# A change to a kernel

A Trainium2 kernel in Tile. Each change is traced through the code before it is run; then its result is given, and at the end why.

## The inputs

From the reference program:

~~~python
D_MODEL = 1024
BATCH = 1
SEQ = 256
DEPTH = 2
CTX_LEN = 256
GRID_W = 64
HEAD_DIM = 64
N_Q_HEADS = 4
N_KV_HEADS = 2
Q_PER_KV = N_Q_HEADS // N_KV_HEADS
Q_W = N_Q_HEADS * HEAD_DIM
KV_W = N_KV_HEADS * HEAD_DIM
FOURIER_GROUPS = 4
FOURIER_GROUP_W = 64
F_W = FOURIER_GROUPS * FOURIER_GROUP_W
N_BRANCH = 4
BRANCH_W = 256
IN_W = 3 * (Q_W + 2 * KV_W) + F_W + N_BRANCH * D_MODEL
Q_BLOCK = 128
WINDOW = 128
NA_KH_MAX = 8
NA_KW = 16
ROPE_THETA = 10000.0
N_EXPERTS = 16
EXPERT_FF = 1024
EC_CAPACITY = 2
N_MOD = 6
DN_ALPHA = (2 * DEPTH) ** 0.25
DN_BETA = (8 * DEPTH) ** -0.25
LN_EPS = 1e-6
RMS_EPS = 1e-6
NEG_INF = -1e30
kernel_name = "hybrid_gated_mixers_ec_moe_dit"
_drawn_inputs = setup_inputs
def setup_inputs(seed: int = 0) -> dict:
    key = jax.random.key(seed)
    ks = jax.random.split(key, 22)
    L, D, E, F = DEPTH, D_MODEL, N_EXPERTS, EXPERT_FF
    def nrm(k, shape, s):
        return jax.random.normal(k, shape, jnp.float32) * s
    return {
        "x": nrm(ks[0], (BATCH, SEQ, D), 1.0),
        "c": nrm(ks[1], (BATCH, D), 1.0),
        "ctx": nrm(ks[2], (BATCH, CTX_LEN, D), 1.0),
        "c_ctx": nrm(ks[3], (D,), 1.0),
        "w_mod": nrm(ks[4], (L, D, N_MOD * D), 0.5 * D ** -0.5),
        "b_mod": nrm(ks[5], (L, N_MOD * D), 0.02),
        "w_in": nrm(ks[6], (L, D, IN_W), D ** -0.5),
        "qk_gain": 1.0 + nrm(ks[7], (L, 2, HEAD_DIM), 0.1),
        "sink_logit": nrm(ks[8], (L, N_Q_HEADS), 0.5),
        "na_rpb": nrm(ks[9], (L, N_Q_HEADS, 2 * NA_KH_MAX - 1, 2 * NA_KW - 1), 0.5),
        "w_branch": nrm(ks[10], (L, N_BRANCH, BRANCH_W, D), DN_BETA * BRANCH_W ** -0.5),
        "w_out": nrm(ks[11], (L, D, D), DN_BETA * D ** -0.5),
        "ln1_g": 1.0 + nrm(ks[12], (L, D), 0.1),
        "ln1_b": nrm(ks[13], (L, D), 0.02),
        "w_router": nrm(ks[14], (L, D, E), D ** -0.5),
        "w_gate": nrm(ks[15], (L, E, D, F), D ** -0.5),
        "w_up": nrm(ks[16], (L, E, D, F), D ** -0.5),
        "w_down": nrm(ks[17], (L, E, F, D), DN_BETA * F ** -0.5),
        "ln2_g": 1.0 + nrm(ks[18], (L, D), 0.1),
        "ln2_b": nrm(ks[19], (L, D), 0.02),
    }
def setup_inputs(seed=0):
    import zlib
    import numpy as np
    out = dict(_drawn_inputs(seed))
    spreads = {}
    factors = {'ctx': 8.0,
     'c_ctx': 4.642,
     'b_mod': 8.0,
     'qk_gain': 8.0,
     'sink_logit': 171.72,
     'na_rpb': 8.0}
    for name, (base, spread) in spreads.items():
        noise = np.random.default_rng([zlib.crc32(name.encode()), seed]).standard_normal(out[name].shape)
        drawn = base * np.exp(spread * noise) if base else spread * noise
        out[name] = __import__('jax').numpy.asarray(drawn.astype(out[name].dtype))
    for name, factor in factors.items():
        out[name] = (out[name] * factor).astype(out[name].dtype)
    return out
~~~

## The kernel

This version passes the check below. Parts that the changes do not touch are left out, as marked.

~~~python
import math
from collections import deque
from contextlib import ExitStack
import concourse.bass as bass
import concourse.tile as tile
from concourse import mybir
from concourse._compat import with_exitstack
F32 = mybir.dt.float32
F32R = mybir.dt.float32r
AF = mybir.ActivationFunctionType
OP = mybir.AluOpType
AX = mybir.AxisListType.X
PSUM = bass.MemoryType.PSUM
D = 1024
S = 256
L = 2
NE = 16
CAP = 32
FF = 1024
NA = 2 * 8 - 1
NB = 2 * 16 - 1
ALPHA = (2 * L) ** 0.25
EPS = 1e-6
GATE0 = 1792
MIX = {"a": (0, 512), "f": (512, 256), "c": (768, 512), "d": (1280, 512)}
BR = {"a": 0, "f": 1, "c": 2, "d": 3}
# ... lines 27 to 33 stand in the diff
def constants():
    import numpy as np
    f4 = np.float32
    p = np.arange(128)
    blocks = {}
    tok = np.arange(S)
# ... lines 40 to 42 left out
    ch = np.arange(64)
# ... lines 44 to 50 left out
    blocks["cc"], blocks["sc"] = cc, sc
    inv = f4(10000.0) ** (-np.arange(0, 32, 2, dtype=f4) / f4(32))
    cos, sin = np.zeros((S, 64)), np.zeros((S, 64))
    for half, pos in enumerate((tok // 64, tok % 64)):
        a = (pos.astype(f4)[:, None] * inv).astype(np.float64)
        cos[:, half * 32:half * 32 + 32] = np.concatenate([np.cos(a), np.cos(a)], 1)
# ... lines 57 to 64 stand in the diff
    ok = (kc[None, :] >= c0[:128, None]) & (kc[None, :] < c0[:128, None] + 16)
    blocks["nam"] = np.where(ok, 0.0, -1e30)
# ... lines 67 to 72 stand in the diff
    return out, np.eye(128, dtype=f4)
@with_exitstack
def trunk(ctx: ExitStack, tc: tile.TileContext, x, c, ctx_in, c_ctx, w_mod, b_mod, w_in, qk_gain,
          sink_logit, na_rpb, w_branch, w_out, ln1_g, ln1_b, w_router, w_gate, w_up, w_down,
          ln2_g, ln2_b, consts, ident_in, out):
    nc = tc.nc
    V, A, G, T = nc.vector, nc.scalar, nc.gpsimd, nc.tensor
    ctx.enter_context(tc.manual_schedule(engines={mybir.EngineType.SP, mybir.EngineType.Pool}))
# ... lines 81 to 87 stand in the diff
        return pool.tile(shape, dt, name="w8", tag="w8", bufs=N_W8)
    def b4(shape, dt=F32):
        return pool.tile(shape, dt, name="b4", tag="b4", bufs=N_B4)
    def t2(shape, dt=F32):
        return pool.tile(shape, dt, name="t2", tag="t2", bufs=N_T2)
    def st(shape, dt=F32):
        return pool.tile(shape, dt, name="st", tag="st", bufs=12)
    def ps_mm(shape=(128, 512)):
        return psum.tile(list(shape), F32, name="mm", tag="mm", bufs=4)
    def ps_t(shape=(128, 512)):
        return psum.tile(list(shape), F32, name="pt", tag="pt", bufs=2)
    def ps_s():
        return psum.tile([128, 2, 512], F32, name="ps", tag="ps", bufs=1)
    def bcast_row(ap, n):
        return bass.AP(tensor=ap.tensor, offset=ap.offset, ap=[[0, 128], [1, n]])
    ident = one.tile([128, 128], F32, name="ident")
    A.dma_start(ident, ident_in)
    csrc = one.tile([16, 128], F32, name="csrc")
    G.dma_start(csrc[0:8], c.rearrange("o (k p) -> (o k) p", p=128))
    G.dma_start(csrc[8:16], c_ctx.rearrange("(k p) -> k p", p=128))
    cst = one.tile([128, N_CONST], F32, name="cst")
    def const(n):
        a, b = CONST_COLS[n]
        return cst[:, a:b]
    cs_t = const("cs").rearrange("p (t n) -> p t n", t=2)
    cos_t = const("cos").rearrange("p (t n) -> p t n", t=2)
    sin_t = const("sin").rearrange("p (t n) -> p t n", t=2)
    win_t = const("win").rearrange("p (t n) -> p t n", t=2)
    ones = one.tile([128, 128], F32, name="ones")
    V.memset(ones, 1.0)
    neg_half = one.tile([128, 8], F32, name="nhalf")
# ... lines 119 to 128 stand in the diff
    V.memset(affp, 0.0)
# ... lines 130 to 141 stand in the diff
    def silu_c():
        e = t2([16, 128])
        A.activation(e, csrc, AF.Exp, scale=-1.0)
        V.tensor_scalar(e, e, 1.0, None, op0=OP.add)
        V.reciprocal(e, e)
        V.tensor_mul(e, e, csrc)
        p = ps_t([128, 2, 8])
# ... lines 149 to 155 stand in the diff
            def go(t, hf=hf):
                nc.sync.dma_start(t, w_mod[l, hf * 512:hf * 512 + 512, ch * 512:ch * 512 + 512]
# ... lines 158 to 183 stand in the diff
        return modT[l][:, 2 * m + kt // 4, kt % 4, j:j + 1]
    gbc = {}
    def g_bcast(l, m, j):
# ... lines 187 to 197 stand in the diff
        c0, n = MIX[m]
        res = []
        if m == "f":
            def go(t):
                nc.sync.dma_start(t, w_in[l, :, c0:c0 + n].rearrange("(k p) n -> p k n", p=128))
            return [(("in", l, m, 0), [128, 8, 256], go)]
        for hf in range(2):
# ... lines 205 to 209 left out
    def gate_raw(l, i, dp):
        c0 = GATE0 + i * D + dp * 256
# ... lines 212 to 223 left out
    def ex_raw(l, e, kind, q):
        w = {"g": w_gate, "u": w_up, "d": w_down}[kind]
        def go(t):
            nc.sync.dma_start(t, w[l, e, q * 256:q * 256 + 256, :].rearrange("(k p) n -> p k n", p=128))
        return (("ex", l, e, kind, q), [128, 2, D], go)
    events = []
    def ev(fn, raws=(), lead=None):
        events.append((fn, list(raws)))
    split_done = {}
    def split(key):
        src = RAW[key]
        shape = [128, src.shape[1], src.shape[2]]
        hi, lo = w8(shape, F32R), w8(shape, F32R)
        A.activation(hi, src, AF.Copy)
        V.tensor_tensor(lo, src, hi.bitcast(F32), op=OP.subtract)
        split_done[key] = (hi, lo)
    st_ = {}
    def layer(l):
        last = l == L - 1
        NT = 2 if last else 4
        NTOK = NT * 128
        hs = st_.get("h")
        loc = {}
# ... lines 247 to 249 left out
        def ut(kt):
# ... lines 251 to 257 left out
            A.activation(u[:, 256:512], p[:, 2:4].rearrange("p t n -> p (t n)"), AF.Identity,
                         scale=mod_scalar(l, 1, kt, 1), bias=mod_scalar(l, 0, kt, 1))
# ... lines 260 to 266 left out
        def small_loads():
            g6 = one.tile([128, 6, 64], F32, name="g6", tag="g6")
            gq = pool.tile([128, 2, 64], F32, name="gq", tag="gq")
            G.dma_start(gq, bass.AP(tensor=qk_gain.tensor, offset=qk_gain.offset + l * 128, ap=[[0, 128], [1, 128]]))
            V.tensor_copy(g6[:, 0:4], gq[:, 0:1].to_broadcast([128, 4, 64]))
            V.tensor_copy(g6[:, 4:6], gq[:, 1:2].to_broadcast([128, 2, 64]))
            loc["g6"] = g6
            snk = pool.tile([128, 2, 4], F32, name="snk", tag="snk")
            G.dma_start(snk[:, 0], bass.AP(tensor=sink_logit.tensor, offset=sink_logit.offset + l * 4, ap=[[0, 128], [1, 4]]))
            V.tensor_scalar(snk[:, 1], snk[:, 0], 8.0, None, op0=OP.mult)
            loc["snk"] = snk
            tz = one.tile([128, 4, 6, 64], F32, name="tz", tag="tz")
            for h2 in range(2):
                rz = b4([128, 2, 6, 64])
                for hf in range(2):
                    for q in range(2):
                        off = na_rpb.offset + (l * 4 + 2 * h2 + q) * NA * NB + (5 - hf) * NB - 48
                        G.dma_start(rz[hf * 64:hf * 64 + 64, q],
                                    bass.AP(tensor=na_rpb.tensor, offset=off, ap=[[1, 64], [NB, 6], [1, 64]]))
                for q in range(2):
                    p = ps_t([128, 384])
                    T.matmul(p, const("flip"), rz[:, q].rearrange("p s k -> p (s k)"), start=True, stop=True)
                    A.activation(tz[:, 2 * h2 + q].rearrange("p s k -> p (s k)"), p, AF.Copy, scale=8.0)
            loc["tz"] = tz
            wr = one.tile([128, 8, NE], F32, name="wr", tag="wr")
            G.dma_start(wr, w_router[l].rearrange("(k p) e -> p k e", p=128))
            loc["wr"] = wr
        acc = {}
        def proj_unit(m, kp):
            c0, n = MIX[m]
            nts = 4 if (not last or m != "f") else 2
            for t in range(nts):
                a = 256 if last and t >= 2 else 0
                if kp == 0:
                    acc[m, t] = ps_mm([128, n - a])
                p = acc[m, t]
                for kt in (2 * kp, 2 * kp + 1):
                    key = ("in", l, m, 0 if m == "f" else kt // 4)
# ... lines 305 to 310 left out
                if kp == 3:
                    if m == "f":
                        if t == 0:
                            loc["g"] = b4([128, 4, 256])
                        A.activation(loc["g"][:, t], p, AF.Copy)
                    else:
                        xt = t2([128, 512])
                        A.activation(xt[:, a:512], p, AF.Copy)
                        loc["x", m, t] = xt
        qk, vv = {}, {}
        def post_alloc(m):
            qk[m] = (b4([128, 2, 512]), b4([128, 2, 512]))
            vv[m] = pool.tile([128, 4, 128], F32, name="v", tag="v", bufs=2)
        def rope(dst, src, t, nh):
            b = t2([128, 6, 64])[:, 0:nh]
            cb = cos_t[:, t].unsqueeze(1).to_broadcast([128, nh, 64])
            s4 = src.rearrange("p h (f b d) -> p h f b d", f=2, b=2)
            b4_ = b.rearrange("p h (f b d) -> p h f b d", f=2, b=2)
            sn = sin_t[:, t].rearrange("p (f b d) -> p f b d", f=2, b=2)
# ... lines 330 to 334 left out
        def post_vec(m, t):
# ... lines 336 to 344 left out
            src = xv
            if m == "a":
# ... lines 347 to 355 left out
                src = xn
# ... lines 357 to 368 left out
        def post_tr(m, t):
# ... lines 370 to 375 left out
            if has_q:
                A.activation(qT[:, :, t * 128:t * 128 + 128], p[:, 0:2], AF.Copy)
            V.tensor_copy(kT[:, :, t * 128:t * 128 + 128], p[:, 2:4])
        br = {}
        def br_alloc(m):
            br[BR[m]] = b4([128, 2, 512])
        def scores(m, u):
            qT, kT = qk[m]
            s = ps_s()
            nm, rs = st([128, 8]), st([128, 8])
            P = b4([128, 2, 512])
            if u[0] == "lat":
                _, t, kv = u
                for hh in range(2):
                    q0 = hh * 64
                    T.matmul(s[:, hh], qT[q0:q0 + 64, kv, t * 128:t * 128 + 128], kT[q0:q0 + 64, kv, 0:512],
                             start=True, stop=True)
# ... lines 393 to 400 stand in the diff
                    V.tensor_tensor(s[:, :, 0:256], s[:, :, 0:256], tzv, op=OP.add)
                    s4 = s[:, :, 0:256].rearrange("p h (r k) -> p h r k", k=64)
                    V.tensor_tensor(s4, s4, const("nam").unsqueeze(1).unsqueeze(1).to_broadcast([128, 2, 4, 64]),
                                    op=OP.add)
                sv = s
                snk = loc["snk"][:, :, 2 * kv:2 * kv + 2]
            else:
                _, t = u
                for kv in range(2):
# ... lines 410 to 428 left out
            else:
                dst = nm[:, 0:ng] if ng == 2 else nm[:, 0:4].rearrange("p (h k) -> p h k", h=2)
# ... lines 431 to 435 left out
            if m == "c":
# ... lines 437 to 440 left out
                A.activation(es[:, 0:ng], es[:, 0:ng], AF.Exp)
                V.tensor_tensor(rs[:, 0:ng], rs[:, 0:ng], es[:, 0:ng], op=OP.add)
            V.reciprocal(rs[:, 0:ng], rs[:, 0:ng])
            for n, (hh, a, b, _h) in enumerate(groups):
                V.tensor_scalar(P[:, hh, a:b], P[:, hh, a:b], rs[:, n:n + 1], None, op0=OP.mult)
            loc["P", m, u] = P
        def p_tr(m, u):
            P = loc["P", m, u]
            if u[0] == "lat":
                pt = b4([128, 4, 2, 128])
                for a in range(2):
                    p = ps_t([128, 2, 2, 128])
                    for k2 in range(2):
                        kt = 2 * a + k2
                        for hh in range(2):
                            T.transpose(p[:, k2, hh], P[:, hh, kt * 128:kt * 128 + 128], ident)
                    dst = pt[:, 2 * a:2 * a + 2]
                    (A.activation(dst, p, AF.Copy) if a else V.tensor_copy(dst, p))
            else:
                pt = b4([128, 2, 2, 2, 128])
                for kt in range(2):
                    p = ps_t([128, 2, 2, 128])
                    for kv in range(2):
                        for hh in range(2):
                            a = kv * 256 + kt * 128
                            T.transpose(p[:, kv, hh], P[:, hh, a:a + 128], ident)
                    dst = pt[:, kt]
                    (A.activation(dst, p, AF.Copy) if kt else V.tensor_copy(dst, p))
            loc["pt", m, u] = pt
        def pv(m, u):
            pt = loc["pt", m, u]
            b = br[BR[m]]
            if u[0] == "lat":
                _, t, kv = u
# ... lines 475 to 480 left out
            else:
                _, t = u
# ... lines 483 to 510 left out
        mg = {}
        def gate_mm(i, dt):
# ... lines 513 to 520 left out
            loc["gp"] = p
        def prod_mm(i, dt):
            wb = RAW["wb", l, i]
            p = ps_mm([128, NTOK])
            for k in range(2):
                T.matmul(p, wb[:, k, dt * 128:dt * 128 + 128], br[i][:, k, 0:NTOK], start=k == 0, stop=k == 1)
# ... lines 527 to 541 stand in the diff
            hi, lo = w8([128, 4, 512], F32R), w8([128, 4, 512], F32R)
            loc["mh", hf], loc["ml", hf] = hi, lo
# ... lines 544 to 551 stand in the diff
                h = b4([128, D])
                src = (x[0] if t < 2 else ctx_in[0])
                nc.sync.dma_start(h, src[(t % 2) * 128:(t % 2) * 128 + 128, :])
                hs_.append(h)
            st_["h"] = hs_
        def ln_load(key, g_, b_):
            t = (b4([128, D]), b4([128, D]))
            G.dma_start(t[0], bcast_row(g_[l], D))
            G.dma_start(t[1], bcast_row(b_[l], D))
            loc[key] = t
        def y_mm(n, t):
            p = ps_mm()
            k = 0
            for kt in range(8):
                hi, lo = split_done["wo", l, n, kt // 4]
# ... lines 567 to 590 left out
        NS = NT // 2
        def router():
# ... lines 593 to 606 left out
            nm, e, sm = st([128, 4]), t2([128, 4, NE]), st([128, 4])
# ... lines 608 to 617 left out
        def choose():
# ... lines 619 to 629 left out
            for t in range(2):
                T.transpose(p[:, t], cur[:, t * 128:t * 128 + 128], ident[0:64, 0:64])
            mk = t2([128, 2, 64])
            V.tensor_copy(mk, p)
            p = ps_t([128, 2, 64])
            T.matmul(p[:, 0], const("tri"), mk[:, 0], start=True, stop=True)
            T.matmul(p[:, 1], ones, mk[:, 0], start=True, stop=False)
            T.matmul(p[:, 1], const("tri"), mk[:, 1], start=False, stop=True)
            V.tensor_tensor(mk, p, mk, op=OP.mult)
            W = 32 * NS
            oh = [b4([128, NE, W]) for _ in range(2)]
            for t in range(2):
                for s in range(NS):
                    V.tensor_tensor(oh[t][:, :, s * 32:s * 32 + 32],
                                    mk[:, t, s * 32:s * 32 + NE].unsqueeze(2).to_broadcast([128, NE, 32]),
                                    const("iota").unsqueeze(1).to_broadcast([128, NE, 32]), op=OP.is_equal)
# ... lines 646 to 652 stand in the diff
                    kt = 2 * k2 + q
                    for s in range(NS):
                        for t in range(2):
                            T.matmul(p[:, q, s], st_["h"][2 * s + t][:, kt * 128:kt * 128 + 128],
                                     loc["oh"][t][:, 4 * gr:4 * gr + 4, s * 32:s * 32 + 32],
                                     start=t == 0, stop=t == 1)
# ... lines 659 to 665 stand in the diff
                        else:
                            V.tensor_scalar(dst, p[:, q, s], mod_scalar(l, 4, kt, s), mod_scalar(l, 3, kt, s),
# ... lines 668 to 711 stand in the diff
                T.transpose(p[:, q], a[:, q * 128:q * 128 + 128], ident)
            hT = t2([128, 4, 128])
            A.activation(hT, p, AF.Copy)
            pd = ps_mm()
            for f in range(8):
                w = RAW["ex", l, e, "d", f // 2]
                fh, q = f // 4, f % 4
# ... lines 719 to 791 stand in the diff
            V.tensor_tensor(m, m, g, op=OP.mult)
            V.scalar_tensor_tensor(h, h, ALPHA, m, op0=OP.mult, op1=OP.add)
            bn = st([128, 2, 6])
            for n in range(2):
# ... lines 796 to 831 left out
        if l == 0:
            def start():
                silu_c()
                load_bias(0)
            ev(start)
            for ch in range(4):
                ev(lambda ch=ch: mod_mm(0, ch), mod_raw(0, ch))
                ev(lambda ch=ch: mod_tr(0, ch))
            ev(lambda: None, [(("cst",), None, lambda _: nc.sync.dma_start(cst, consts))])
        ev(small_loads)
        ev(ut_alloc)
        for kt in range(8):
            ev(lambda kt=kt: ut(kt))
        modq = deque()
        if l == 0:
            for ch in range(4, 12):
                modq.append((0, ch))
            for ch in range(12):
# ... lines 850 to 862 left out
        for m in ms:
            rs = in_raw(l, m)
            for r in rs:
                hf = r[0][3]
# ... lines 867 to 869 left out
        for n, (m, kp) in enumerate(seq):
            while nxt < len(keys) and seq.index(keys[nxt]) <= n + 1:
                r = order[keys[nxt]]
                split_ev(r[0], r)
                nxt += 1
            if kp == 0 and m != "f":
                ev(lambda m=m: post_alloc(m))
            ev(lambda m=m, kp=kp: proj_unit(m, kp))
            if kp == 3:
                if m == "f":
                    def al():
                        br_alloc("f")
                    f_(al)
                    for s in range(NS):
                        f_(lambda s=s: fourier_a(s))
                        f_(lambda s=s: fourier_b(s), mark=("br", 1) if s == NS - 1 else None)
                else:
                    for t in range(4):
                        ev(lambda m=m, t=t: post_vec(m, t))
                        f_(lambda m=m, t=t: post_tr(m, t))
                    attn_fill(m)
            run_fill(2)
            if modq and n % 2 == 1 and n > 1:
# ... lines 893 to 900 stand in the diff
        pend = [None]
        for n, (i, dp) in enumerate(tiles):
            if dp == 0:
                until(("br", i))
                ev(lambda: None, [wb_raw(l, i)])
            for d2 in range(2):
                dt = dp * 2 + d2
                def unit(i=i, dt=dt):
                    gate_mm(i, dt)
                    pp = prod_mm(i, dt)
# ... lines 911 to 916 left out
                ev(unit)
                run_fill(1 if len(fill) < 20 else 2)
            if modq and n % 1 == 0:
                for _ in range(2 if len(modq) > 16 - n else 1):
                    if not modq:
                        break
# ... lines 923 to 930 stand in the diff
            gate_post(*pend[0])
        if l == 0:
            ev(lambda: None, [(("hre",), None, lambda _: reload_h())])
        ev(last_gate)
        def prep():
            for j in range(NS):
# ... lines 937 to 940 left out
        for hf in range(2):
# ... lines 942 to 944 left out
        for n in range(2):
            for t in range(NT):
# ... lines 947 to 954 left out
                if n == 0 and t == NT - 1:
                    for hf in range(2):
                        split_ev(("wo", l, 1, hf), wo_raw(l, 1, hf))
        def y_last():
            y_post(*yp[0])
            ln_apply(yp[0][1], "ln1", loc["bn", yp[0][1]])
        ev(y_last)
        ev(router)
# ... lines 963 to 992 stand in the diff
    for t in range(4):
        h = b4([128, D])
        src = x[0] if t < 2 else ctx_in[0]
        nc.sync.dma_start(h, src[(t % 2) * 128:(t % 2) * 128 + 128, :])
        h0.append(h)
    st_["h"] = h0
    for l in range(L):
# ... lines 1000 to 1021 stand in the diff
_INS = ['x', 'c', 'ctx', 'c_ctx', 'w_mod', 'b_mod', 'w_in', 'qk_gain', 'sink_logit', 'na_rpb', 'w_branch',
        'w_out', 'ln1_g', 'ln1_b', 'w_router', 'w_gate', 'w_up', 'w_down', 'ln2_g', 'ln2_b']
_OUTS = [((1, 256, 1024), 'float32')]
def kernel(**inputs):
# ... lines 1026 to 1033 left out
    for name, a in [(n, _np.ascontiguousarray(inputs[n])) for n in _INS] + [("consts", tables), ("eye", eye)]:
        arrays[f"in_{name}_dram"] = a
        args.append(nc.dram_tensor(f"in_{name}_dram", a.shape, _mybir.dt.from_np(a.dtype), kind="ExternalInput").ap())
    for i, (shape, dtype) in enumerate(_OUTS):
        dt = _mybir.dt.from_np(_np.dtype(dtype))
        args.append(nc.dram_tensor(f"out_{i}_dram", shape, dt, kind="ExternalOutput").ap())
# ... lines 1040 to 1044 left out
~~~

## The check

Each version is built for the chip and then run in the instruction-level simulator with its race detector on. The run must end, and the outputs must be finite and agree with the reference within bounds. A version can fail by a data race, a semaphore race, a deadlock, NaN or inf, wrong values, a read of memory that it has not written, or a refusal by the build. The simulator fills memory that was never written with NaN and refuses most reads of bytes that still belong to an earlier tile. Tile gives a tile its slot at its first write; tiles of one tag take their slots in the order in which the code first writes them, while other ready work may be reordered; a deadlock over slots is found when the kernel is built.

## Change 1, to the kernel above

~~~diff
--- before.py
+++ after.py
@@ -27,7 +27,7 @@
 CONST_COLS = {}
 _o = 0
 for _n, _w in (("cs", 1024), ("cc", 128), ("sc", 128), ("cos", 128), ("sin", 128),
-               ("win", 512), ("nam", 64), ("tri", 128), ("flip", 128), ("iota", 32)):
+               ("win", 256), ("nam", 64), ("tri", 128), ("flip", 128), ("iota", 32), ("sel", 2)):
     CONST_COLS[_n] = (_o, _o + _w)
     _o += _w
 N_CONST = _o
@@ -57,8 +57,8 @@
         sin[:, half * 32:half * 32 + 32] = np.concatenate([-np.sin(a), np.sin(a)], 1)
     blocks["cos"] = cos.reshape(2, 128, 64).transpose(1, 0, 2).reshape(128, 128)
     blocks["sin"] = sin.reshape(2, 128, 64).transpose(1, 0, 2).reshape(128, 128)
-    win = np.where(np.abs(tok[:, None] - tok[None, :]) <= 128, 0.0, -1e30)
-    blocks["win"] = win.reshape(2, 128, S).transpose(1, 0, 2).reshape(128, 512)
+    lower = np.where(p[None, :] <= p[:, None], 0.0, -1e30)
+    blocks["win"] = np.concatenate([lower, lower.T], 1)
     col = tok % 64
     c0 = np.clip(col - 8, 0, 48)
     kc = np.arange(64)
@@ -67,6 +67,7 @@
     blocks["tri"] = (p[:, None] <= p[None, :]).astype(f4)
     blocks["flip"] = (p[:, None] // 64 * 64 + 63 - p[:, None] % 64 == p[None, :]).astype(f4)
     blocks["iota"] = np.broadcast_to(np.arange(1, 33), (128, 32))
+    blocks["sel"] = (p[:, None] % 32 == np.arange(2)[None, :]).astype(f4)
     out = np.empty((128, N_CONST), f4)
     for n, (a, b) in CONST_COLS.items():
         out[:, a:b] = blocks[n]
@@ -81,7 +82,7 @@
     one = ctx.enter_context(tc.tile_pool(name="one", bufs=1))
     pool = ctx.enter_context(tc.tile_pool(name="pool", bufs=1))
     psum = ctx.enter_context(tc.tile_pool(name="psum", bufs=1, space=PSUM))
-    N_RAW, N_W8, N_B4, N_T2 = 4, 8, 15, 8
+    N_RAW, N_W8, N_B4, N_T2 = 4, 8, 16, 8
     def raw_t(shape):
         return pool.tile(shape, F32, name="raw", tag="raw", bufs=N_RAW)
     def w8(shape, dt=F32):
@@ -119,10 +120,8 @@
     V.memset(neg_half, -0.5)
     c_st = one.tile([128, 8, 32], F32, name="c_st")
     V.memset(c_st, 0.0)
-    brow, bT, modT = [], [], []
+    bT, modT = [], []
     for l in range(L):
-        brow.append(one.tile([128, 4, 128], F32, name=f"brow{l}"))
-        V.memset(brow[l], 0.0)
         bT.append(one.tile([128, 48], F32, name=f"bT{l}"))
         modT.append(one.tile([128, 12, 4, 2], F32, name=f"modT{l}"))
     affp = one.tile([128, 2, 2, 32], F32, name="affp")
@@ -130,12 +129,6 @@
     def load_bias(l):
         bsrc = t2([48, 128])
         G.dma_start(bsrc, b_mod[l].rearrange("(k p) -> k p", p=128))
-        for j in range(2):
-            for n, c0 in enumerate((4, 10)):
-                for g in range(4):
-                    G.dma_start(brow[l][g * 32 + j:g * 32 + j + 1, 2 * n:2 * n + 2, :],
-                                bass.AP(tensor=b_mod.tensor, offset=b_mod.offset + l * 6 * D + c0 * 512 + g * 128,
-                                        ap=[[1, 1], [512, 2], [1, 128]]))
         p = ps_t([128, 48])
         T.transpose(p, bsrc, ident[0:48, 0:48])
         V.tensor_copy(bT[l], p)
@@ -149,7 +142,6 @@
         T.transpose(p.rearrange("p j k -> p (j k)"), e, ident[0:16, 0:16])
         V.tensor_copy(c_st[:, :, 0:2].rearrange("p k j -> p j k"), p)
     RAW = {}
-    mrows = {}
     def mod_raw(l, ch):
         out_ = []
         for hf in range(2):
@@ -158,26 +150,23 @@
                                   .rearrange("(k p) n -> p k n", p=128))
             out_.append((("mod", l, ch, hf), [128, 4, 512], go))
         return out_
+    mrows = {}
     def mod_mm(l, ch):
-        p = ps_t([128, 128])
-        for kt in range(8):
-            w = RAW["mod", l, ch, kt // 4]
+        p = ps_t()
+        for r in range(2):
             for g in range(4):
-                T.matmul(p[g * 32:g * 32 + 32, :], c_st[:, kt, :], w[:, kt % 4, g * 128:g * 128 + 128],
-                         start=kt == 0, stop=kt == 7)
-        tag, n = ("grow", 8) if ch in (4, 5, 10, 11) else ("mrow", 2)
-        m = pool.tile([128, 128], F32, name=tag, tag=tag, bufs=n)
+                kt = 4 * r + g
+                T.matmul(p[g * 32:g * 32 + 32, :], c_st[:, kt, :], RAW["mod", l, ch, r][:, g, :],
+                         start=r == 0, stop=r == 1)
+        m = t2([128, 512])
         mrows[l, ch] = m
-        if ch in (4, 5, 10, 11):
-            V.tensor_add(m, p, brow[l][:, (0, 1)[ch % 2] + (2 if ch > 5 else 0), :])
-        else:
-            V.tensor_copy(m, p)
+        V.tensor_copy(m, p)
     def mod_tr(l, ch):
-        p = ps_t([128, 4, 32])
-        T.transpose(p.rearrange("p g j -> p (g j)"), mrows[l, ch], ident)
+        p = ps_t([128, 4, 2])
+        for g in range(4):
+            T.matmul(p[:, g], mrows[l, ch][:, g * 128:g * 128 + 128], const("sel"), start=True, stop=True)
         mt = modT[l][:, ch]
-        V.tensor_tensor(mt, p[:, :, 0:2],
-                        bT[l][:, ch * 4:ch * 4 + 4].unsqueeze(2).to_broadcast([128, 4, 2]), op=OP.add)
+        V.tensor_tensor(mt, p, bT[l][:, ch * 4:ch * 4 + 4].unsqueeze(2).to_broadcast([128, 4, 2]), op=OP.add)
         if ch in (2, 3, 8, 9):
             V.tensor_scalar(mt, mt, 1.0, None, op0=OP.add)
     def mod_scalar(l, m, kt, j):
@@ -187,11 +176,10 @@
         t = b4([128, D])
         gbc[l, m, j] = t
         for n in range(2):
-            row = mrows[l, 2 * m + n]
             p = ps_mm()
             for g in range(4):
-                q = g * 32 + j
-                T.matmul(p[:, g * 128:g * 128 + 128], ident[:, q:q + 1].to_broadcast([128, 128]), row,
+                T.matmul(p[:, g * 128:g * 128 + 128],
+                         modT[l][:, 2 * m + n, g, j:j + 1].to_broadcast([128, 128]), ident,
                          start=True, stop=True)
             A.activation(t[:, n * 512:n * 512 + 512], p, AF.Copy)
     def in_raw(l, m):
@@ -393,8 +381,9 @@
                 groups = [(hh, 0, 512, 2 * kv + hh) for hh in range(2)]
                 ng = 2
                 if m == "c":
-                    V.tensor_tensor(s[:, :, 0:256], s[:, :, 0:256],
-                                    win_t[:, t].unsqueeze(1).to_broadcast([128, 2, 256]), op=OP.add)
+                    a = 128 * (1 - t)
+                    V.tensor_tensor(s[:, :, a:a + 128], s[:, :, a:a + 128],
+                                    win_t[:, t].unsqueeze(1).to_broadcast([128, 2, 128]), op=OP.add)
                 if m == "d":
                     a = (2 - 2 * t) * 64
                     tzv = loc["tz"].rearrange("p h s k -> p h (s k)")[:, 2 * kv:2 * kv + 2, a:a + 256]
@@ -527,15 +516,13 @@
             return p
         def gate_post(i, dt, gp, pp):
             e = t2([128, NTOK])
-            A.activation(e, gp, AF.Exp, scale=-1.0)
-            V.tensor_scalar(e, e, 1.0, None, op0=OP.add)
-            V.reciprocal(e, e)
+            A.activation(e, gp, AF.Tanh, scale=0.5)
             if i == 0:
                 if dt % 2 == 0:
                     mg[dt // 2] = b4([128, 2, 512])
-                V.tensor_tensor(mg[dt // 2][:, dt % 2, 0:NTOK], e, pp, op=OP.mult)
+                V.scalar_tensor_tensor(mg[dt // 2][:, dt % 2, 0:NTOK], e, 1.0, pp, op0=OP.add, op1=OP.mult)
             else:
-                V.tensor_tensor(e, e, pp, op=OP.mult)
+                V.scalar_tensor_tensor(e, e, 1.0, pp, op0=OP.add, op1=OP.mult)
                 m = mg[dt // 2][:, dt % 2, 0:NTOK]
                 G.tensor_tensor(m, m, e, op=OP.add)
         def merged_split(hf):
@@ -544,8 +531,10 @@
             for q in range(2):
                 src = mg[2 * hf + q][:, :, 0:NTOK]
                 h_, l_ = hi[:, 2 * q:2 * q + 2, 0:NTOK], lo[:, 2 * q:2 * q + 2, 0:NTOK]
-                A.activation(h_, src, AF.Copy)
-                V.tensor_tensor(l_, src, h_.bitcast(F32), op=OP.subtract)
+                A.activation(h_, src, AF.Copy, scale=0.5)
+                for k in range(2):
+                    V.scalar_tensor_tensor(l_[:, k], src[:, k], 0.5, h_[:, k].bitcast(F32),
+                                           op0=OP.mult, op1=OP.subtract)
         def reload_h():
             hs_ = []
             for t in range(4):
@@ -646,7 +635,7 @@
             loc["oh"] = oh
         W = 32 * NS
         def gather(gr):
-            xs = w8([128, 8, 4, W])
+            xs = [b4([128, 4, 4, W]) for _ in range(2)]
             for k2 in range(4):
                 p = ps_mm([128, 2, NS, 4, 32])
                 for q in range(2):
@@ -659,7 +648,7 @@
                 for q in range(2):
                     kt = 2 * k2 + q
                     for s in range(NS):
-                        dst = xs[:, kt, :, s * 32:s * 32 + 32]
+                        dst = xs[kt // 4][:, kt % 4, :, s * 32:s * 32 + 32]
                         if (q + s) % 2:
                             A.activation(dst, p[:, q, s], AF.Identity, scale=mod_scalar(l, 4, kt, s),
                                          bias=mod_scalar(l, 3, kt, s))
@@ -668,44 +657,37 @@
                                             op0=OP.mult, op1=OP.add)
             loc["xs", gr] = xs
         def scat_mat(gr):
-            dup = 128 // W
-            ow = []
-            for t in range(2):
-                o = t2([128, 4, dup, W])
-                ow.append(o.rearrange("p e u c -> p e (u c)"))
-                for s in range(NS):
-                    oh = loc["oh"][t][:, 4 * gr:4 * gr + 4, s * 32:s * 32 + 32]
-                    af = affp[:, t, s, 4 * gr:4 * gr + 4]
-                    for u in range(dup):
-                        G.tensor_tensor(o[:, :, u, s * 32:s * 32 + 32], oh,
-                                        af.unsqueeze(2).to_broadcast([128, 4, 32]), op=OP.mult)
-            sm = [b4([128, 2, 2, 128]) for _ in range(2)]
-            for h in range(2):
-                p = ps_t([128, 2, 2, 128])
-                for q in range(2):
-                    for t in range(2):
-                        T.transpose(p[:, q, t], ow[t][:, 2 * h + q], ident)
-                A.activation(sm[h], p, AF.Copy)
+            ow = t2([128, NS, 2, 4, 32])
+            for s in range(NS):
+                for t in range(2):
+                    G.tensor_tensor(ow[:, s, t], loc["oh"][t][:, 4 * gr:4 * gr + 4, s * 32:s * 32 + 32],
+                                    affp[:, t, s, 4 * gr:4 * gr + 4].unsqueeze(2).to_broadcast([128, 4, 32]),
+                                    op=OP.mult)
+            p = ps_t([128, NS, 2, 128])
+            for s in range(NS):
+                for t in range(2):
+                    T.transpose(p[:, s, t], ow[:, s, t].rearrange("p e c -> p (e c)"), ident)
+            sm = pool.tile([128, NS, 2, 128], F32, name="sm", tag="sm", bufs=2)
+            A.activation(sm, p, AF.Copy)
             loc["sm", gr] = sm
+            loc["y", gr] = [b4([128, D]) for _ in range(NS)]
         moe = {}
+        def swiglu(n, pg, pu):
+            a = t2([n, 512])
+            A.activation(a, pg, AF.Tanh, scale=0.5)
+            V.scalar_tensor_tensor(a, a, 1.0, pg, op0=OP.add, op1=OP.mult)
+            V.scalar_tensor_tensor(a, a, 0.5, pu, op0=OP.mult, op1=OP.mult)
+            return a
         def gu0(e):
             xs = loc["xs", e // 4]
             pg, pu = ps_mm(), ps_mm()
-            for q in range(4):
+            for kt in range(8):
                 for kind, p in (("g", pg), ("u", pu)):
-                    w = RAW["ex", l, e, kind, q]
-                    for k in range(2):
-                        kt = 2 * q + k
-                        for fh in range(2):
-                            T.matmul(p[fh * 64:fh * 64 + 64], xs[:, kt, e % 4], w[:, k, fh * 512:fh * 512 + 512],
-                                     start=kt == 0, stop=kt == 7)
-            a = t2([128, 512])
-            A.activation(a, pg, AF.Exp, scale=-1.0)
-            V.tensor_scalar(a, a, 1.0, None, op0=OP.add)
-            V.reciprocal(a, a)
-            V.tensor_tensor(a, a, pg, op=OP.mult)
-            V.tensor_tensor(a, a, pu, op=OP.mult)
-            return a
+                    w = RAW["ex", l, e, kind, kt // 2]
+                    for fh in range(2):
+                        T.matmul(p[fh * 64:fh * 64 + 64], xs[kt // 4][:, kt % 4, e % 4],
+                                 w[:, kt % 2, fh * 512:fh * 512 + 512], start=kt == 0, stop=kt == 7)
+            return swiglu(128, pg, pu)
         def down0(e, a):
             p = ps_t([128, 4, 128])
             for q in range(4):
@@ -719,73 +701,55 @@
                 for dh in range(2):
                     T.matmul(pd[dh * 64:dh * 64 + 64], hT[:, q, fh * 64:fh * 64 + 64],
                              w[:, f % 2, dh * 512:dh * 512 + 512], start=f == 0, stop=f == 7)
-            y = t2([128, 512])
-            A.activation(y, pd, AF.Copy)
-            return y
-        def scat0(e, y):
-            sm = loc["sm", e // 4][(e % 4) // 2]
-            for s in range(2):
-                for t in range(2):
-                    p = ps_s()
-                    for dh in range(2):
-                        r = dh * 64 + s * 32
-                        T.matmul(p[:, dh], sm[r:r + 32, e % 2, t], y[r:r + 32], start=True, stop=True)
-                    pv_ = p.rearrange("p a b -> p (a b)")
-                    if e == 0:
-                        moe[2 * s + t] = b4([128, D])
-                        V.tensor_copy(moe[2 * s + t], pv_)
-                    else:
-                        V.tensor_tensor(moe[2 * s + t], moe[2 * s + t], pv_, op=OP.add)
+            r = (e % 4) * 32
+            for dh in range(2):
+                for s in range(2):
+                    src = pd[dh * 64 + s * 32:dh * 64 + s * 32 + 32]
+                    dst = loc["y", e // 4][s][r:r + 32, dh * 512:dh * 512 + 512]
+                    (V.tensor_copy(dst, src) if s else A.activation(dst, src, AF.Copy))
         def gu1(e):
             xs = loc["xs", e // 4]
             p = ps_mm()
-            for q in range(4):
+            for kt in range(8):
                 for j, kind in enumerate(("g", "u")):
-                    w = RAW["ex", l, e, kind, q]
-                    for k in range(2):
-                        kt = 2 * q + k
-                        for fh in range(2):
-                            r = j * 64 + fh * 32
-                            T.matmul(p[r:r + 32], xs[:, kt, e % 4], w[:, k, fh * 512:fh * 512 + 512],
-                                     start=kt == 0, stop=kt == 7)
-            a = t2([64, 512])
-            A.activation(a, p[0:64], AF.Exp, scale=-1.0)
-            V.tensor_scalar(a, a, 1.0, None, op0=OP.add)
-            V.reciprocal(a, a)
-            V.tensor_tensor(a, a, p[0:64], op=OP.mult)
-            V.tensor_tensor(a, a, p[64:128], op=OP.mult)
-            return a
+                    w = RAW["ex", l, e, kind, kt // 2]
+                    for fh in range(2):
+                        r = j * 64 + fh * 32
+                        T.matmul(p[r:r + 32], xs[kt // 4][:, kt % 4, e % 4],
+                                 w[:, kt % 2, fh * 512:fh * 512 + 512], start=kt == 0, stop=kt == 7)
+            return swiglu(64, p[0:64], p[64:128])
         def down1(e, a):
             p = ps_t([128, 4, 64])
             for q in range(4):
                 T.transpose(p[:, q], a[:, q * 128:q * 128 + 128], ident[0:64, 0:64])
             hT = t2([128, 4, 64])
             A.activation(hT, p, AF.Copy)
-            pd = ps_mm()
-            for q in range(4):
-                for fh in range(2):
-                    f = fh * 4 + q
-                    w = RAW["ex", l, e, "d", f // 2]
+            pd = ps_mm([128, 256])
+            for f in range(8):
+                w = RAW["ex", l, e, "d", f // 2]
+                fh, q = f // 4, f % 4
+                for dq in range(4):
+                    T.matmul(pd[dq * 32:dq * 32 + 32], hT[:, q, fh * 32:fh * 32 + 32],
+                             w[:, f % 2, dq * 256:dq * 256 + 256], start=f == 0, stop=f == 7)
+            r = (e % 4) * 32
+            for dq in range(4):
+                dst = loc["y", e // 4][0][r:r + 32, dq * 256:dq * 256 + 256]
+                src = pd[dq * 32:dq * 32 + 32]
+                (V.tensor_copy(dst, src) if dq % 2 else A.activation(dst, src, AF.Copy))
+        def scat(gr):
+            for s in range(NS):
+                for t in range(2):
+                    p = ps_s()
                     for dh in range(2):
-                        r = dh * 64 + fh * 32
-                        T.matmul(pd[r:r + 32], hT[:, q, fh * 32:fh * 32 + 32],
-                                 w[:, f % 2, dh * 512:dh * 512 + 512], start=q == 0, stop=q == 3)
-            y = t2([128, 512])
-            A.activation(y, pd, AF.Copy)
-            return y
-        def scat1(e, y):
-            sm = loc["sm", e // 4][(e % 4) // 2]
-            for t in range(2):
-                p = ps_s()
-                for dh in range(2):
-                    r = dh * 64
-                    T.matmul(p[:, dh], sm[r:r + 64, e % 2, t], y[r:r + 64], start=True, stop=True)
-                pv_ = p.rearrange("p a b -> p (a b)")
-                if e == 0:
-                    moe[t] = b4([128, D])
-                    V.tensor_copy(moe[t], pv_)
-                else:
-                    V.tensor_tensor(moe[t], moe[t], pv_, op=OP.add)
+                        T.matmul(p[:, dh], loc["sm", gr][:, s, t], loc["y", gr][s][:, dh * 512:dh * 512 + 512],
+                                 start=True, stop=True)
+                    pv_ = p.rearrange("p a b -> p (a b)")
+                    k = 2 * s + t
+                    if gr == 0:
+                        moe[k] = b4([128, D])
+                        V.tensor_copy(moe[k], pv_)
+                    else:
+                        V.tensor_tensor(moe[k], moe[k], pv_, op=OP.add)
         def moe_end(t):
             h, m = st_["h"][t], moe[t]
             g = gbc[l, 5, t // 2]
@@ -893,8 +857,7 @@
                 ll, ch = modq.popleft()
                 ev(lambda ll=ll, ch=ch: (load_bias(1) if (ll, ch) == (1, 0) else None))
                 ev(lambda ll=ll, ch=ch: mod_mm(ll, ch), mod_raw(ll, ch))
-                if ch not in (4, 5, 10, 11):
-                    ev(lambda ll=ll, ch=ch: mod_tr(ll, ch))
+                ev(lambda ll=ll, ch=ch: mod_tr(ll, ch))
         tiles = [(i, dp) for i in range(4) for dp in range(4)]
         r0 = gate_raw(l, 0, 0)
         split_ev(r0[0], r0)
@@ -923,8 +886,7 @@
                     ll, ch = modq.popleft()
                     ev(lambda ll=ll, ch=ch: (load_bias(1) if (ll, ch) == (1, 0) else None))
                     ev(lambda ll=ll, ch=ch: mod_mm(ll, ch), mod_raw(ll, ch))
-                    if ch not in (4, 5, 10, 11):
-                        ev(lambda ll=ll, ch=ch: mod_tr(ll, ch))
+                    ev(lambda ll=ll, ch=ch: mod_tr(ll, ch))
         while fill:
             run_fill(1)
         def last_gate():
@@ -963,30 +925,28 @@
         ev(choose)
         ev(lambda: gather(0))
         ev(lambda: scat_mat(0))
-        gu, down, scat = (gu1, down1, scat1) if last else (gu0, down0, scat0)
-        prevy = [None]
+        gu, down = (gu1, down1) if last else (gu0, down0)
         for e in range(NE):
             gus = [ex_raw(l, e, k, q) for q in range(4) for k in ("g", "u")]
-            ds = [ex_raw(l, e, "d", q) for q in ((0, 2, 1, 3) if last else (0, 1, 2, 3))]
+            ds = [ex_raw(l, e, "d", q) for q in range(4)]
             box = {}
             def s1(e=e, box=box):
                 box["a"] = gu(e)
             ev(s1, gus)
-            if prevy[0] is not None:
-                ev(lambda pb=prevy[0], e=e: scat(e - 1, pb["y"]))
+            if e % 4 == 0 and e:
+                ev(lambda e=e: scat(e // 4 - 1))
             if e % 4 == 2 and e < 14:
                 ev(lambda e=e: gather(e // 4 + 1))
                 ev(lambda e=e: scat_mat(e // 4 + 1))
             def s2(e=e, box=box):
-                box["y"] = down(e, box["a"])
+                down(e, box["a"])
             ev(s2, ds)
-            prevy[0] = box
         def moe_prep():
             for j in range(NS):
                 g_bcast(l, 5, j)
             ln_load("ln2", ln2_g, ln2_b)
         ev(moe_prep)
-        ev(lambda pb=prevy[0]: scat(NE - 1, pb["y"]))
+        ev(lambda: scat(3))
         for t in range(NT):
             ev(lambda t=t: moe_end(t))
     h0 = []
@@ -1000,22 +960,21 @@
         layer(l)
     LEAD = 16
     flat = [(j, r) for j, (fn, rs) in enumerate(events) for r in rs]
-    pos = 0
-    exn = [0]
+    pos, used, n_ex = 0, 0, 0
     for j, (fn, rs) in enumerate(events):
-        need = 0
-        while pos < len(flat) and (flat[pos][0] <= j or (pos < len(flat) and
-              sum(1 for q in flat[max(0, pos - LEAD):pos] if q[0] > j) < LEAD)):
+        used += len(rs)
+        while pos < min(len(flat), used + LEAD):
             key, shape, go = flat[pos][1]
             if shape is None:
-                if flat[pos][0] > j + 6:
-                    break
                 go(None)
             else:
-                is_ex = key[0] == "ex"
-                if is_ex and flat[pos][0] > j and not any(e[0] == "x" for e in ()):
-                    pass
-                RAW[key] = raw_t(shape)
+                if key[0] == "ex":
+                    ring = n_ex % (N_RAW + N_W8)
+                    n_ex += 1
+                    RAW[key] = raw_t(shape) if ring < N_RAW else w8(shape)
+                else:
+                    n_ex = 0
+                    RAW[key] = raw_t(shape)
                 go(RAW[key])
             pos += 1
         fn()
~~~

### Trace

1. The hunks, in diff order.
   - Constants: `win` 512 to 256 columns, new `sel` of 2 columns.
   - `N_B4` 15 to 16; `brow` and its DMAs removed.
   - `mod_mm`/`mod_tr`: one [128,512] `pt` bank, an [128,512] `t2` tile, and `sel` in place of the transpose.
   - `g_bcast` reads `modT`. The window add covers 128 columns.
   - `gate_post` uses Tanh, and `merged_split` scales by 0.5.
   - `gather`: `xs` moves from one `w8` tile to two `b4` tiles. `scat_mat`: new `sm` tag with 2 buffers, and `y` in two or one `b4` tiles.
   - `gu`/`down` rewritten; `scat` runs once per four experts. Modulation chunks 4, 5, 10 and 11 now get `mod_tr`.
   - Loader: `pos < min(len(flat), used + LEAD)`, no `j + 6` stop, and `ex` tiles alternate over 4 `raw` and 8 `w8`.

2. Window. For t=0, a=128: query p, key 128+k, allowed when k <= p, which is `lower`. For t=1, a=0: query 128+p, key k, allowed when p <= k, which is `lower.T`. The untouched halves have distance at most 127. Closed.

3. Does the new modulation sum every kt? Trip r=0, g=0 takes kt 0 into rows 0-31; r=0, g=3 takes kt 3 into rows 96-127; r=1, g=3 takes kt 7 there. `start=r == 0` acts on separate quadrants, and the Trainium skill's PSUM page makes the zero region bank by written quadrant. Then `sel[q, j]` is 1 at q % 32 == j, so row j of all four groups is summed. Columns 2 to 31 of `c_st` are zero from the memset. Closed.

4. Is `sel` loaded before the first `mod_tr`? The `cst` item follows 4 x 2 = 8 raw items, so its flat index is 8. At event 0, `used`=0 and the loop runs to 16, so `go(None)` comes before `fn()`. Closed.

5. `g_bcast`: `lhsT` is one `modT` column broadcast to 128 columns, K=128, and `rhs` is the identity. Output [m, c] is modT[c], bias included. The added `mod_tr` calls write chunks 4, 5, 10 and 11 first. Closed.

6. Gates: 1 + tanh(x/2) is twice the sigmoid, and `merged_split` halves both parts: `hi` rounds 0.5*src, `lo` is 0.5*src - hi. In `swiglu`, (1+tanh)*pg*0.5*pu is silu times pu, with one PSUM tensor operand in each Vector operation. Closed.

7. Scatter. For e=5, r=32: `down0` puts both halves of each stream into rows 32-63 of `y[s]`. `sm` rows are e*32+c from the transpose of `ow`, so K=128 contracts four experts. All four row groups are written before `scat`. `scat(0)` comes after `gu(4)`, and `scat(3)` at the end. In layer 1, dq 0 to 3 cover 4 x 256 = 1024 columns. Closed.

8. Is `b4` short in the middle of the experts? At e=6 in layer 0: h 4, moe 4, oh 2, xs of group 1 2, y of group 1 2, new xs 2, which is 16. `y` of group 2 is first written in `down(8)`, after `scat(1)` has read `y` of group 1. Sixteen slots suffice.

9. `hre` is now issued up to 16 items early. In code order, the `b4` tiles still to be read then are mg 4 and the outputs of branches `c` and `d`, 2. With 4 reloaded h the printed part stays within 16. Some fill order is in left-out lines; this gives no finding.

10. Does the expert ring through `w8` agree with the other `w8` users? Let N be the flat index of layer 0's first expert item. The last items before it are four `wo` items at N-4 to N-1, each consumed by `split_ev`, then `hre` at N-5. `split` writes `hi, lo = w8(...), w8(...)`, two `w8` slots per weight. `merged_split` takes two for each hf, four in all, which live through `y_mm`.
    - Expert items 0-3 take `raw`, and items 4-11 take `w8`.
    - Item N+4 is issued once `used + 16 > N+4`, so from `used` = N-11. That is before every `wo` split: at the first one, `used` is at most N-3 and the loop has reached N+13 before `fn()` runs.
    - So in code order all eight expert `w8` tiles come before the hi/lo tiles of `wo` and before the merged tiles (those events lie between).

11. Could the scheduler let the splits go first? Tiles of one tag are first written in code order, so the hi/lo of `wo` must follow the DMA writes of expert items 4 to 11. SP is in the manual schedule, and its queue order is `wo` x4, ex0 to ex3 in `raw`, then ex4 in `w8`.
    - `raw` has 4 slots. ex0 to ex3 are the four `raw` tiles after the four `wo` tiles, so they need the `wo` tiles released.
    - A `wo` raw tile is released only after its `split` has read it.
    - That `split` writes a `w8` tile ordered after ex4.
    - ex4 is behind ex3 on SP.
    This closes a circle: ex3 waits for a `wo` split, the split waits for the first write of ex4, and ex4 waits for ex3.

12. Would more `raw` room break it? No. The eight expert `w8` tiles would need all eight slots ahead of the `wo` splits and be released only by `gu`/`down`, which come after `router`, which needs `y_mm`, which needs the `wo` splits still asking for `w8`. The old loader looked as far ahead, but its expert tiles used only `raw`, so no split stood behind them in the `w8` order. Layer 1 repeats the shape.

13. Weighing. Arithmetic, layouts and first reads of `sel`, `sm` and `y` all close. The `w8` circle needs no timing and depends only on code order and slot counts, so it should be met when the schedule is built, before any value is computed. The forecast is a slot deadlock from expert loads placed in `w8` ahead of the `wo` splits.

Verdict before the run: it deadlocks (chance of passing: 8 in 100).

### Result

The version deadlocked.

~~~text
DeadlockException: Deadlock detected!
Tile raw_104 (needed by I-105, InstDMACopy from kernel.py::149) is waiting for a slot of tag 'raw' (without tag= or offset=, a tile's tag is its name) of pool 'pool' (bufs=4); all of that tag's slots are held by raw_100, raw_102, raw_96, raw_98.
If the tiles on a line above must be live at the same time, raise bufs= for their tag or give some of them another tag.
  line 999, in kernel: with _tile.TileContext(nc) as tc:
~~~

## Trying a fix

Line 149 is the w_mod load in mod_raw; raw_104 is the tile refused and raw_96 to raw_102 hold its 4 slots. Chunk 0 can finish, so these are most likely chunks 1 and 2, and raw_104 begins chunk 3. mod_tr now reads const("sel"), but cst is queued on SP behind all eight modulation tiles. Tag pt keeps code order: mod_mm(0, 1) follows mod_tr(0, 0), which waits for cst; cst waits behind raw_104, and raw_104 needs chunk 1 released. Step 4 checked issue order only. The old transpose needed no constants. Loading cst first breaks the circle at its root. The same slip of code order against SP order is steps 10 to 11's w8 circle: ex loads there must wait until the last wo split is emitted, while ex0 to ex3 may stay early.

~~~diff
--- before.py
+++ after.py
@@ -798,9 +798,9 @@
                 silu_c()
                 load_bias(0)
+            ev(lambda: None, [(("cst",), None, lambda _: nc.sync.dma_start(cst, consts))])
             ev(start)
             for ch in range(4):
                 ev(lambda ch=ch: mod_mm(0, ch), mod_raw(0, ch))
                 ev(lambda ch=ch: mod_tr(0, ch))
-            ev(lambda: None, [(("cst",), None, lambda _: nc.sync.dma_start(cst, consts))])
         ev(small_loads)
         ev(ut_alloc)
@@ -966,4 +966,6 @@
         while pos < min(len(flat), used + LEAD):
             key, shape, go = flat[pos][1]
+            if key[0] == "ex" and n_ex >= N_RAW and ("wo", key[1], 1, 1) not in split_done:
+                break
             if shape is None:
                 go(None)
~~~

The constants need no rotating slot, so mod_tr can run while later modulation tiles wait. The first four expert tiles use raw; the eight in w8 now follow every wo and merged split in code order, and their events come later still, so no due load is withheld. Left risks: reload_h, issued up to 16 items early, may exhaust the 16 b4 slots beside attention tiles, and left-out split order is only inferred. A pass is somewhat more likely than not. Chance of passing: 60 in 100.

The patched version passed the check.

The run confirms that the patched version builds and agrees with the reference; it was not run on a chip. Moving `cst` cures the fault. The `w8` guard went in with it and no run tested it alone; its place against the merged splits rests on left-out lines. The guard gives up the earliest lookahead of expert loads past `ex3`. `cst` could also go on the Activation queue, as `ident` does. "The old transpose needed no constants" holds for `cst` only: it read `ident`.

## Why change 1 failed

The rule comes from the order stated under "The check", joined with `tc.manual_schedule` on SP: a load that a same-tag first write depends on may not stand on SP behind a load that waits for a release behind that write. Before the change, `mod_tr` read `ident`, loaded by `A.dma_start`, so nothing in the modulation events waited for `cst`, and its place as item 8 was harmless.

On a chip. The build stops while the instructions are being ordered, so no program exists and nothing reaches a chip.

The trace in hindsight. The forecast of a deadlock was right, but by another cause: the trace blamed expert tiles in `w8`, while the build stopped at the modulation loads.

Step 4 ends "Closed." on issue order alone; item 8 can be issued in code before `fn()` and still wait on SP.

Step 13 is false in "The forecast is a slot deadlock from expert loads" as the cause of this stop, and its "first reads of `sel`, `sm` and `y` all close" is false for `sel`.

Steps 10 to 12 describe a second circle that no run showed, and they rest partly on left-out lines. The patched version guards against it, but its pass does not show whether the guard was needed. Step 9's early `reload_h` is kept in the patched version and met no deadlock there.

To carry over. When a matmul gains a constant operand, find the queue position of that constant's DMA: on a manually ordered queue, check whether loads ahead of it need slots whose release stands, through same-tag first-write order, behind that matmul.
